# A change to a kernel

A Trainium2 kernel in raw Bass. Each change is traced through the code before it is run; then its result is given, and at the end why.

## The inputs

From the reference program:

~~~python
D_MODEL = 1024
BATCH = 1
SEQ = 256
DEPTH = 2
N_EVEN = (DEPTH + 1) // 2
N_ODD = DEPTH // 2
A_WIDTH = D_MODEL // 2
A_GROUP = 128
A_GROUPS = A_WIDTH // A_GROUP
A_CHUNK = 128
LN_EPS = 1e-5
B_WIDTH = D_MODEL // 2
B_HEAD = 64
B_HEADS = B_WIDTH // B_HEAD
LORA_W = 64
LORA_A = 64
LORA_G = 128
GN_EPS = 64e-5
SHIFT_W = 3 * B_WIDTH + LORA_W + LORA_A + LORA_G
EVEN_IN = 2 * A_WIDTH + SHIFT_W
C_HEAD = 64
C_HEADS = D_MODEL // C_HEAD
C_PATTERNS = ((128, 1), (512, 4), (2048, 16))
Q_BLOCK = 128
NEG_INF = -1e30
D_FF = 2816
CONV_WIDTH = 3
RMS_EPS = 1e-6
N_EVEN_2 = (DEPTH + 1) // 2
N_ODD_2 = DEPTH // 2
N_SUB = 3
FFN_RES = 0.5
D_FF_2 = ((8 * D_MODEL // 3 + 127) // 128) * 128
POOL_WINDOWS = (2, 4, 8, 16)
POOL_GROUPS = len(POOL_WINDOWS)
POOL_DIM = D_MODEL // 2
POOL_GROUP_DIM = POOL_DIM // POOL_GROUPS
D_SSM = D_MODEL
SSD_HEADDIM = 64
SSD_HEADS = D_SSM // SSD_HEADDIM
SSD_GROUPS = 2
D_STATE = 128
CONV_K = 4
CONV_DIM = D_SSM + 2 * SSD_GROUPS * D_STATE
def setup_inputs(seed=0):
    out = dict(first_inputs(seed))
    for name, value in second_inputs(seed + 1).items():
        if name != "x":
            out[name + "_2"] = value
    for name, value in third_inputs(seed + 2).items():
        if name != "x":
            out[name + "_3"] = value
    return out
def setup_inputs(seed=0):
    import zlib
    import numpy as np
    out = dict(_drawn_inputs(seed))
    spreads = {}
    factors = {'ev_ln_g': 5.213,
     'ev_ln_b': 4.75,
     'ev_b_s': 3.521,
     'ev_w2': 6.523,
     'ev_a0': 2.914,
     'ev_k_k': 8.0,
     'ev_k_a': 6.025,
     'ev_gn_g': 6.441,
     'ev_gn_b': 5.47,
     'od_norm': 8.0,
     'pool_scale_2': 5.388,
     'ssd_conv_b_2': 6.823,
     'ssd_d_2': 6.97,
     'ssd_norm_g_2': 3.486,
     'mla_q_norm_g_2': 8.0,
     'mla_kv_norm_g_2': 7.605,
     'gla_out_norm_3': 3.205,
     'conv_b_3': 4.033}
    for name, (base, spread) in spreads.items():
        noise = np.random.default_rng([zlib.crc32(name.encode()), seed]).standard_normal(out[name].shape)
        drawn = base * np.exp(spread * noise) if base else spread * noise
        out[name] = jnp.asarray(drawn.astype(out[name].dtype))
    for name, factor in factors.items():
        out[name] = (out[name] * factor).astype(out[name].dtype)
    return out
~~~

## The kernel

This version passes the check below. Parts that the changes do not touch are left out, as marked.

~~~python
from contextlib import ExitStack
import numpy as np
import concourse.bass as bass
from concourse import mybir
F32 = mybir.dt.float32
F32R = mybir.dt.float32r
I32 = mybir.dt.int32
ALU = mybir.AluOpType
ACT = mybir.ActivationFunctionType
P = 128
T = 256
NCH = T // P
D = 1024
KD = D // P
DFF = 2816
KF = DFF // P
TILES = 16
UNIT = TILES * P
SLOTS = 3
HALF_E = float(np.exp(-0.5))
# ... lines 21 to 27 left out
STAGES = ['ev', 'ffn0', 'dil', 'ffn1', 'fin1', 'ffn2', 'ssd', 'ffn3', 'ffn4', 'mla', 'ffn5', 'fin2', 'gla', 'ffn6', 'fin3']
BASE = {}
UNITS = 0
# ... lines 31 to 57 left out
def shape_constants():
# ... lines 59 to 69 left out
    pair = lev[:, 0].T
    out["ev"] = np.concatenate([pair, lev[:, 1:].reshape(P, -1), lev[:, 0]], 1)
    out["ev_mid"] = np.concatenate([s <= t, s < t], 1).astype(int) - (s <= 63)
    tt, kk = np.arange(T)[:, None], np.arange(T)[None, :]
# ... lines 74 to 88 left out
    out["ssd"] = np.concatenate([np.tile(cnt, (P, 1)), sel.reshape(P, -1)], 1)
# ... lines 90 to 99 left out
class Steps:
# ... lines 101 to 107 left out
    def at(self, name):
        return self.known[name] if self.known is not None else 1
def three_blocks(nc, dram, out, counts):
    S = Steps(counts)
    stack = ExitStack()
    with stack:
        def sb(name, shape, dt=F32):
            return stack.enter_context(nc.sbuf_tensor(name, shape, dt))
        def sem(name):
            return stack.enter_context(nc.semaphore(name))
        ring = sb("ring", [P, SLOTS, UNIT])
# ... lines 119 to 128 stand in the diff
        const = sb("const", [P, NCONST])
        mod = sb("mod", [P, 144])
# ... lines 131 to 148 stand in the diff
        lo_ready = [sem(f"lo_ready{i}") for i in range(SLOTS)]
        z_free = sem("z_free")
        taps_done, silu_done, g_done = sem("taps_done"), sem("silu_done"), sem("g_done")
        ghi_done, glo_done = sem("ghi_done"), sem("glo_done")
# ... lines 153 to 158 left out
        def after(name):
            return steps[name.split(":")[0]], S.at(name)
        def step(name):
            S.mark(name)
            return steps[name.split(":")[0]], 1
# ... lines 164 to 180 left out
            return v.rearrange(f"p ({' '.join(names)}) -> p {' '.join(names)}", **dict(zip(names[1:], shape[1:])))
        ones, ident, blk64, tri = C("ones"), C("ident"), C("blk64"), C("tri", 256)
        eps_at = {e: const[:, CCOL["eps"] + j:CCOL["eps"] + j + 1] for e, j in EPS_COL.items()}
        order = [n for n, _, _ in STREAM]
# ... lines 185 to 190 stand in the diff
            n += count[name] if kind[name] == "A" else 22 if name in conv_ffns else 0
        nconv = {"ffn0": 0, "ffn1": 1, "ffn6": 2}
        def hi(act, n, i=0):
            if not isinstance(i, int) or n < UNITS:
                act.wait_ge(w_full[n % SLOTS], 16 * (n // SLOTS + 1) + i * 16)
                if n >= SLOTS:
                    act.wait_ge(unit_done, n - SLOTS + 1 + i * 3)
                act.activation(w_hi[:, n % SLOTS], ring[:, n % SLOTS], ACT.Copy).then_inc(hi_ready, 1)
        def lo(dve, n, i=0):
            if not isinstance(i, int) or n < UNITS:
                dve.wait_ge(hi_ready, n + 1 + i * 3)
                dve.tensor_tensor(w_lo[:, n % SLOTS], ring[:, n % SLOTS], w_hi[:, n % SLOTS],
                                  ALU.subtract).then_inc(lo_ready[n % SLOTS], 1)
        def lo_half(dve, n, half):
# ... lines 205 to 209 left out
            if half == 1:
                done.then_inc(lo_ready[n % SLOTS], 1)
        def product(pe, o, w, a_hi, a_lo, first, last, **kw):
            pe.matmul(o, w[0], a_hi, start=first, stop=False, **kw)
            pe.matmul(o, w[0], a_lo, start=False, stop=False, **kw)
            return pe.matmul(o, w[1], a_hi, start=False, stop=last, **kw)
        def a_unit(pe, n, bank, i=0, blocks=2, ks=KD, parts=None):
            pe.wait_ge(lo_ready[n % SLOTS], n // SLOTS + 1 + i)
            s = n % SLOTS
            if parts:
                for k in range(ks):
                    pe.wait_ge(*after(f"act:{parts}.hi{k}"))
                    for b in range(2):
                        c, o = (2 * k + b) * P, ps[bank][:, b * T:(b + 1) * T]
                        pe.matmul(o, w_hi[:, s, c:c + P], h_hi[:, k], start=b == 0 and k == 0, stop=False,
                                  skip_group_check=True)
                        pe.matmul(o, w_lo[:, s, c:c + P], h_hi[:, k], start=False, stop=False, skip_group_check=True)
                for k in range(ks):
                    if k % 2 == 0:
                        pe.wait_ge(*after(f"dve:{parts}.lo{k // 2}"))
                    for b in range(2):
                        c, o = (2 * k + b) * P, ps[bank][:, b * T:(b + 1) * T]
                        done = pe.matmul(o, w_hi[:, s, c:c + P], h_lo[:, k], start=False, stop=b == 1 and k == ks - 1,
                                         skip_group_check=True)
            for b in range(0 if parts else blocks):
                for k in range(ks):
                    c = (2 * k + b) * P
                    done = product(pe, ps[bank][:, b * T:(b + 1) * T], (w_hi[:, s, c:c + P], w_lo[:, s, c:c + P]),
                                   h_hi[:, k], h_lo[:, k], k == 0, k == ks - 1)
            done.then_inc(unit_done, 1)
        def a_unit_by_token(pe, n, bank):
            pe.wait_ge(lo_ready[n % SLOTS], n // SLOTS + 1)
            s = n % SLOTS
            for c in range(NCH):
                o = ps[bank][:, c * T:(c + 1) * T]
                for k in range(KD):
                    t = slice(c * P, (c + 1) * P)
                    wh, wl = w_hi[:, s, k * T:(k + 1) * T], w_lo[:, s, k * T:(k + 1) * T]
                    pe.matmul(o, h_hi[:, k, t], wh, start=k == 0, stop=False)
                    pe.matmul(o, h_lo[:, k, t], wh, start=False, stop=False)
                    done = pe.matmul(o, h_hi[:, k, t], wl, start=False, stop=k == KD - 1)
            done.then_inc(unit_done, 1)
        def b_unit(pe, n, i, a_hi, a_lo, first, last, tag=None):
            pe.wait_ge(lo_ready[n % SLOTS], n // SLOTS + 1 + i)
# ... lines 254 to 267 stand in the diff
            norm_act_squares(act, tag, src, kb, eps, ready, dst)
            if between:
                between()
# ... lines 271 to 286 stand in the diff
                act.wait_ge(*after(f"dve:{tag}.h{k}"))
                src, dest = hf[:, dst + k], h_hi[:, dst + k]
                done = act.activation(dest, src, ACT.Copy) if shift is None else \
                    act.activation(dest, src, ACT.Identity, bias=shift(k))
# ... lines 291 to 311 stand in the diff
                                         scalar=gain(k), in1=rstd_over, op0=ALU.mult,
                                         op1=ALU.mult).then_inc(*step(f"dve:{tag}.h{k}"))
            for q in range(kb // 2 if split else 0):
                dve.wait_ge(*after(f"act:{tag}.hi{2 * q + 1}"))
                k = dst + 2 * q
                if shift is None:
                    done = dve.tensor_tensor(h_lo[:, k:k + 2], hf[:, k:k + 2], h_hi[:, k:k + 2], ALU.subtract)
                else:
                    for j in range(2):
                        done = dve.scalar_tensor_tensor(out=h_lo[:, k + j], in0=hf[:, k + j], scalar=shift(k + j),
# ... lines 322 to 339 stand in the diff
        def b_stage_pe(pe, name, waits, tag, shift=0):
            for l in range(count[name]):
                if waits[l]:
                    pe.wait_ge(*after(waits[l]))
                far = 2 * l >= KD
                end = l == count[name] - 1
                b_unit(pe, BASE[name] + l, 0, lambda kk: e_hi[:, 2 * l + kk - KD] if far else h_hi[:, (2 * l + kk + shift) % KD],
                       lambda kk: e_lo[:, 2 * l + kk - KD] if far else h_lo[:, (2 * l + kk + shift) % KD],
                       l == 0, end, tag if end else None)
        def between_of(s):
            n = last_unit[s] + (1 if s.startswith("ffn") else 2)
            return n if n < UNITS else None
        def b_stage_act(act, name, owed=0):
            for l in range(count[name] - owed):
                hi(act, BASE[name] + l + SLOTS)
        def b_stage_dve(dve, name, owed=0):
# ... lines 356 to 385 left out
        def a_stage_act(act, name, off, ch, tok=None, by_token=0, half_last=False, behind={}):
            b = BASE[name]
            def one(n, i):
                act.wait_ge(unit_done, n + 1 + i * 3)
# ... lines 390 to 393 left out
            if half_last:
                n = b + ch - 1
                act.wait_ge(unit_done, n + 1)
# ... lines 397 to 399 left out
            for l in range(ch, ch + by_token):
                act.wait_ge(unit_done, b + l + 1)
# ... lines 402 to 418 left out
        def mod_dve(dve, f, j, i):
# ... lines 420 to 424 left out
            if j == 1:
                dve.wait_ge(m_done, 2 * FFN_TURNS * f + 2 + i * 2)
                dve.tensor_tensor(mod[:, bass.ds(36 * f + i * 4, 4)], m_sum[:],
                                  vec[:, bass.ds(VCOL["mod_b_2"] + 36 * f + i * 4, 4)], ALU.add).then_inc(m_part, 1)
# ... lines 429 to 447 left out
        def ffn_pe(pe, name, parts):
# ... lines 449 to 455 left out
                        pe.wait_ge(g_done, 22 * f + m - 1 + i * 2)
                a_unit(pe, n, m % 2, i, parts=parts if m == 0 else None)
            def down(j, n, i):
                pe.wait_ge(glo_done, 22 * f + 2 * j + 2 + i * 2)
                b_unit(pe, n, i, lambda kk: g_hi[:, 2 * j + kk] if isinstance(i, int) else g_hi[:, 2 * j + kk + 2 * i],
                       lambda kk: g_lo[:, 2 * j + kk] if isinstance(i, int) else g_lo[:, 2 * j + kk + 2 * i],
                       j == 0, j == 10, name if j == 10 else None)
            ffn_order(pe, name, up, down)
        def ffn_act(act, name):
            f = int(name[3:])
            conv = name in conv_ffns
            def up(m, n, i):
                e = m % 2
                act.wait_ge(unit_done, n + 1 + i * 3)
                if conv:
# ... lines 471 to 474 left out
                    for half in range(2):
                        done = act.activation(acc[:, e, half], ps[e][:, half * T:(half + 1) * T], ACT.Identity,
                                              scale=vat("fcw" + name[3:], 88 + 22 * half + m + i * 2),
# ... lines 478 to 488 left out
                dst = g_hi[:, m] if isinstance(i, int) else g_hi[:, m + 2 * i]
                act.activation(dst, gf[:, e], ACT.Copy).then_inc(ghi_done, 1)
                if m == KF - 1:
                    hi(act, n + SLOTS)
            def down(j, n, i):
                if j < 10:
                    hi(act, n + SLOTS, i)
                if j == 0 and name in ("ffn0", "ffn3"):
                    act.wait_ge(load_sem("c"), 16 if name == "ffn0" else 32)
                    act.activation(m_cs, m_cs, ACT.Silu).then_inc(*step(f"act:{name}.c"))
            ffn_order(act, name, up, down)
        def ffn_dve(dve, name):
            f = int(name[3:])
            conv = name in conv_ffns
            def up(m, n, i):
                e = m % 2
                if conv:
# ... lines 506 to 508 left out
                    for half in range(2):
                        dve.scalar_tensor_tensor(out=acc[:, e, half, 1:T], in0=zs[:, e, half, 0:T - 1],
                                                 scalar=vat("fcw" + name[3:], 44 + 22 * half + m + i * 2),
                                                 in1=acc[:, e, half, 1:T], op0=ALU.mult,
                                                 op1=ALU.add).then_inc(taps_done, 1)
                    for half in range(2):
                        dve.wait_ge(taps_done, k + half + 1 + i * 8)
                        dve.scalar_tensor_tensor(out=acc[:, e, half, 2:T], in0=zs[:, e, half, 0:T - 2],
                                                 scalar=vat("fcw" + name[3:], 22 * half + m + i * 2),
                                                 in1=acc[:, e, half, 2:T], op0=ALU.mult,
                                                 op1=ALU.add).then_inc(taps_done, 1)
                if m % 2 == 0:
                    lo(dve, n + SLOTS, i)
                dve.wait_ge(silu_done, 22 * f + m + 1 + i * 2)
                if 22 * f + m >= 2:
                    dve.wait_ge(glo_done, 22 * f + m - 1 + i * 2)
# ... lines 525 to 527 left out
                dve.tensor_tensor(gf[:, e], val, sil[:, e], ALU.mult).then_inc(g_done, 1)
                if m % 2 == 1 and m < KF - 1:
                    lo(dve, n + SLOTS, i)
                if name in MODS and not isinstance(i, int):
# ... lines 532 to 538 stand in the diff
                    mod_gains(dve, MODS[name] // 2)
            ffn_order(dve, name, up, down)
        def ffn_pool(pool, name):
            f = int(name[3:])
            def up(m, n, i):
                pool.wait_ge(ghi_done, 22 * f + m + 1 + i * 2)
# ... lines 545 to 555 stand in the diff
        raw_of = {b: 4 + j for j, b in enumerate(ORDER)}
        EV_UNITS = 11
        ev_pm = carve(EB, 14, T)
        ev_xc = carve(EW, 4, T)
# ... lines 560 to 606 left out
            s = load_sem("ev")
# ... lines 608 to 613 left out
        def ev_pool(pool):
            pool.wait_ge(load_sem("ev"), 96)
            pool.tensor_tensor(ev_ws, ev_ws, by_block(tri[:, 0:P], 4), ALU.mult).then_inc(*step("pool:ev.ws"))
# ... lines 617 to 626 left out
        def ev_pe_early(pe):
            raw, pm = ev_raw, ev_pm
            for l in range(EV_UNITS):
# ... lines 630 to 634 left out
                if l == 5:
                    pe.wait_ge(*after("act:ev.sq"))
# ... lines 637 to 640 left out
                    pe.wait_ge(load_sem("ev"), 96)
# ... lines 642 to 824 left out
        def ev_act_early(act):
            raw, pm = ev_raw, ev_pm
            for l in range(EV_UNITS):
# ... lines 828 to 858 left out
                if l == 8:
# ... lines 860 to 863 left out
                    for b in range(4):
                        done = act.activation(ev_e1[:, b].rearrange("p c e t -> p (c e t)"), ps[3 + b][:], ACT.Exp,
                                              scale=-HALF_E)
# ... lines 867 to 973 left out
        def ev_dve(dve):
# ... lines 975 to 994 left out
            for m in range(16):
# ... lines 996 to 1001 left out
                dve.tensor_tensor(ev_m4[m // 8][:, m % 8].rearrange("p (f e) t -> p f e t", f=2),
                                  bank(6 + m % 2, 2, 2, P), tri2.unsqueeze(1).broadcast_to([P, 2, 2, P]), ALU.mult).then_inc(*step(f"dve:ev.m4_{m}"))
# ... lines 1004 to 1016 left out
            for l in range(6):
                for g in range(4):
                    dve.wait_ge(*after(f"pe:ev.xx{l}_{g}"))
# ... lines 1020 to 1026 left out
                    done.then_inc(*step(f"dve:ev.xx{l + 1}_{g}"))
# ... lines 1028 to 1050 left out
            dve.reciprocal(hroot[:, 1], hroot[:, 0]).then_inc(*step("dve:ev.ors"))
            dve.wait_ge(*after("pe:ev.oover"))
            for j in range(2):
# ... lines 1054 to 1061 left out
                dve.tensor_tensor(ev_oc[:, s], ev_oc[:, s], ev_bonus[:, s], ALU.add).then_inc(*step(f"dve:ev.ob{j}"))
                dve.wait_ge(*after(f"dve:ev.ob{j}"))
                dve.tensor_tensor(ev_yb[:, s], ev_oc[:, s], ev_g[:, s], ALU.mult).then_inc(*step(f"dve:ev.yb{j}"))
            for j in range(2):
                dve.wait_ge(*after(f"act:ev.ybhi{j}"))
                dve.tensor_tensor(h_lo[:, 4 + 2 * j:6 + 2 * j], ev_yb[:, 2 * j:2 * j + 2], h_hi[:, 4 + 2 * j:6 + 2 * j],
                                  ALU.subtract).then_inc(*step(f"dve:ev.yblo{j}"))
# ... lines 1069 to 1093 left out
        last_unit = dict(ffn_last)
        for a, b in (("ev", "ev_out"), ("dil", "od_out"), ("ssd", "ab_out"), ("mla", "mla_o"), ("gla", "mix_out")):
            if b in BASE:
                last_unit[a] = BASE[b] + count[b] - 1
        mixers = {
            "pe": {}, "act": {}, "dve": {}, "pool": {},
        }
        def source_ready(i):
# ... lines 1102 to 1108 stand in the diff
            b_stage_pe(pe, "ev_out", ["dve:ev.yalo", None, "dve:ev.yblo0", "dve:ev.yblo1"], "ev")
        def ev_all_act(act):
            ev_act_early(act)
            ev_act(act)
            b_stage_act(act, "ev_out", owed=1)
        def ev_all_dve(dve):
            ev_dve_early(dve)
            ev_dve(dve)
            b_stage_dve(dve, "ev_out", owed=2)
# ... lines 1118 to 1121 left out
        def att_pe(pe, a):
# ... lines 1123 to 1125 left out
            for k in range(n + 3):
                if k < n:
                    if k >= 2:
                        pe.wait_ge(*after(f"dve:{t}.max{k - 2}"))
                    pair = (2 * k, 2 * k + 1)
                    terms = [a["terms"](h) for h in pair]
                    last = len(terms[0]) - 1
# ... lines 1133 to 1140 left out
                if m >= 0:
                    pe.wait_ge(*after(f"act:{t}.pt{m}"))
                    if m % 2 == 0 and m >= 4:
                        pe.wait_ge(*after(f"dve:{t}.lo{m // 2 - 2}"))
# ... lines 1145 to 1164 left out
        def att_act(act, a):
            t, n = a["tag"], a["heads"] // 2
            for k in range(1, n + 4):
# ... lines 1168 to 1185 left out
                if m >= 0 and m % 2 == 1:
                    j = m // 2
                    act.wait_ge(*after(f"pe:{t}.o{m}"))
                    act.activation(h_hi[:, 2 * j:2 * j + 2], bank(6 + j % 2, 2, T), ACT.Copy).then_inc(*step(f"act:{t}.hi{j}"))
        def att_dve(dve, a):
            t, n = a["tag"], a["heads"] // 2
            for k in range(n + 3):
                if k < n:
# ... lines 1194 to 1196 left out
                    for h in (2 * k, 2 * k + 1):
                        for c in range(NCH):
                            done = dve.tensor_tensor_reduce(out=att_rows(a, h, c), in0=scores_of(h)[c], in1=a["bias"](h, c),
                                                            scale=1.0, scalar=-3e38, op0=ALU.add, op1=ALU.max,
# ... lines 1201 to 1206 left out
                if 0 <= m < n:
                    pair = slice(2 * m, 2 * m + 2)
                    dve.wait_ge(*after(f"act:{t}.e{m}"))
                    dve.reciprocal(a["st"][:, 3, pair], a["st"][:, 2, pair]).then_inc(*step(f"dve:{t}.r{m}"))
# ... lines 1211 to 1217 left out
                if m >= 0 and m % 2 == 1:
                    j = m // 2
                    dve.wait_ge(*after(f"act:{t}.hi{j}"))
                    dve.tensor_tensor(h_lo[:, 2 * j:2 * j + 2], bank(6 + j % 2, 2, T), h_hi[:, 2 * j:2 * j + 2],
                                      ALU.subtract).then_inc(*step(f"dve:{t}.lo{j}"))
# ... lines 1223 to 1265 left out
        mla = {
            "tag": "mla.att", "heads": 16, "scale": float(1 / np.sqrt(96)),
            "terms": lambda h: [(head_rows(ml_q, h), head_rows(ml_k, h)),
                                (ml_q[32 * (h % 4):32 * (h % 4) + 32, 8 + h // 4],
                                 ml_in[32 * (h % 4):32 * (h % 4) + 32, 8])],
            "v": lambda h, s: ml_v[:, s, 64 * h:64 * h + 64],
# ... lines 1272 to 1274 left out
        def mla_pe(pe):
            for l in range(5):
                if l >= 3:
                    pe.wait_ge(z_free, zbase["mla_in"] + l - 2)
# ... lines 1279 to 1287 stand in the diff
                src = ml_in[:, 8] if j == 4 else ml_q[:, 8 + j]
                done = pe.matmul(bank(2 + j // 2, 2, T)[:, j % 2], ml_rot, src, start=True, stop=True)
            done.then_inc(*step("pe:mla.rot"))
            for w in ("act:mla.kv.hi1", "dve:mla.kv.lo0"):
                pe.wait_ge(*after(w))
            n = BASE["ukv"]
            pe.wait_ge(lo_ready[n % SLOTS], n // SLOTS + 1)
            for c in range(NCH):
                for half in range(2):
                    o = ps[6 * c + half][:]
                    for kk in range(2):
# ... lines 1299 to 1304 left out
            done.then_inc(unit_done, 1)
# ... lines 1306 to 1309 left out
        def mla_act(act):
            act.dma_start(ml_c, dram["c_mla"]).then_inc(load_sem("mla"), 16)
            act.dma_start(ml_pos.bitcast(I32), dram["pos"].partition_broadcast(P)).then_inc(load_sem("mla"), 16)
            def copy(l):
                w = 2 * T if l < 4 else T
                act.wait_ge(unit_done, BASE["mla_in"] + l + 1)
# ... lines 1316 to 1324 left out
            act.wait_ge(*after("dve:mla.q.rstd"))
# ... lines 1326 to 1330 left out
            act.activation(ml_cos, ml_ang, ACT.Sin, scale=0.5).then_inc(*step("act:mla.sin"))
            act.wait_ge(unit_done, BASE["ukv"] + 1)
# ... lines 1333 to 1336 left out
            act.wait_ge(unit_done, BASE["ukv"] + 2)
# ... lines 1338 to 1343 left out
            b_stage_act(act, "mla_o", owed=1)
        def mla_dve(dve):
            for l in range(3):
                lo(dve, BASE["mla_in"] + l + SLOTS)
            norm_dve_root(dve, "mla.q")
# ... lines 1349 to 1354 stand in the diff
            dve.wait_ge(*after("dve:mla.pos"))
            dve.tensor_scalar(ml_ang, ml_turn, ml_invf, None, ALU.mult).then_inc(*step("dve:mla.a0"))
            dve.wait_ge(*after("dve:mla.a0"))
            dve.tensor_scalar(ml_turn, ml_ang, float(1 / (2 * np.pi)), MAGIC, ALU.mult, ALU.add).then_inc(*step("dve:mla.t0"))
            dve.wait_ge(*after("dve:mla.t0"))
            dve.tensor_scalar(ml_turn, ml_turn, MAGIC, None, ALU.subtract).then_inc(*step("dve:mla.t1"))
            for j in range(3):
                dve.wait_ge(*after("dve:mla.t1" if j == 0 else f"dve:mla.a{j}"))
                dve.scalar_tensor_tensor(out=ml_ang, in0=ml_turn, scalar=-float(TWO_PI[j]), in1=ml_ang, op0=ALU.mult,
                                         op1=ALU.add).then_inc(*step(f"dve:mla.a{j + 1}"))
# ... lines 1365 to 1371 left out
            dve.tensor_scalar(ml_cos, ml_cos, -2.0, 1.0, ALU.mult, ALU.add).then_inc(*step("dve:mla.c1"))
# ... lines 1373 to 1383 left out
            dve.tensor_tensor(ml_in[:, 8], ml_in[:, 8], ml_t[:, 4], ALU.add).then_inc(*step("dve:mla.rope"))
# ... lines 1385 to 1412 left out
        def ssd_pool(pool):
            pool.wait_ge(load_sem("ssd"), 32)
# ... lines 1415 to 1423 left out
            for g in range(4):
                src = sd_pb if g % 2 else sd_pa
# ... lines 1426 to 1428 left out
            pool.tensor_tensor(sd_pd, sd_pd, sd_u, ALU.subtract).then_inc(*step("pool:ssd.d"))
# ... lines 1430 to 1469 left out
            pe.wait_ge(load_sem("ssd"), 32)
# ... lines 1471 to 1513 left out
            s = load_sem("ssd")
# ... lines 1515 to 1695 left out
        def gla_pe(pe):
# ... lines 1697 to 1704 left out
            def sums():
# ... lines 1706 to 1819 left out
        def gla_dve(dve):
# ... lines 1821 to 1825 left out
            def softplus():
                dve.wait_ge(*after("dve:gla.neg"))
                dve.wait_ge(*after("act:gla.ln"))
                dve.tensor_tensor(gl_sp, gl_sp, gl_tmp, ALU.add).then_inc(*step("dve:gla.sp"))
# ... lines 1830 to 1841 left out
            for b in range(8):
                if b % 2 == 0:
                    dve.wait_ge(*after(f"act:gla.gsq{b // 2}"))
                if b == 4:
                    dve.wait_ge(*after("act:gla.grms"))
                    dve.reciprocal(hroot[:, 1, 0:8], hroot[:, 0, 0:8]).then_inc(*step("dve:gla.grs"))
# ... lines 1848 to 1858 left out
            for h in range(4):
                s = slice(2 * h, 2 * h + 2)
                dve.wait_ge(*after(f"act:gla.ghi{h}"))
                dve.tensor_tensor(h_lo[:, s], gl_r[:, s], h_hi[:, s], ALU.subtract).then_inc(*step(f"dve:gla.glo{h}"))
            b_stage_dve(dve, "br_gla", owed=1)
            dve.wait_ge(*after("act:gla.gates"))
            for q in range(4):
                dve.wait_ge(*(after(f"pe:gla.a.b{q}") if q < 3 else (unit_done, BASE["br_gla"] + 4)))
# ... lines 1867 to 1872 left out
            for q in range(4):
                s = slice(2 * q, 2 * q + 2)
                dve.wait_ge(*(after(f"pe:gla.b.b{q}") if q < 3 else (unit_done, BASE["br_moba"] + 2)))
                dve.tensor_tensor(gl_gb[:, s], bank(2 + q, 2, T), gl_gb[:, s], ALU.mult).then_inc(*step(f"dve:gla.mb{q}"))
                dve.wait_ge(*after(f"dve:gla.mb{q}"))
                dve.tensor_tensor(gl_mixed[:, s], gl_mixed[:, s], gl_gb[:, s], ALU.add).then_inc(*step(f"dve:gla.mx{q}"))
            for q in range(4):
# ... lines 1880 to 1882 left out
                dve.tensor_tensor(h_lo[:, p:p + 2], gl_mixed[:, s], h_hi[:, p:p + 2], ALU.subtract).then_inc(*step(f"dve:gla.mlo{q}"))
# ... lines 1884 to 1887 left out
        with nc.Block() as block:
            @block.sync
            def _(sp):
                sp.dma_start(x[:], dram["x"].rearrange("p (k t) -> p k t", k=KD)).then_inc(x_in, 16)
                sp.dma_start(const[:], dram["const"]).then_inc(const_in, 16)
                sp.dma_start(vec[:], dram["vec"]).then_inc(vec_in, 16)
                for n in range(SLOTS):
                    sp.dma_start(ring[:, n], dram["weights"][n]).then_inc(w_full[n], 16)
                def units(n, end):
                    turns = (end - n) // 3
                    with sp.Fori(0, turns, 1) as i:
                        for j in range(3):
                            sp.wait_ge(lo_ready[(n + j) % SLOTS], (n + j) // SLOTS + i)
                            sp.dma_start(ring[:, (n + j) % SLOTS], dram["weights"][n + j + i * 3]).then_inc(
                                w_full[(n + j) % SLOTS], 16)
                    for m in range(n + 3 * turns, end):
                        sp.wait_ge(lo_ready[m % SLOTS], m // SLOTS)
                        sp.dma_start(ring[:, m % SLOTS], dram["weights"][m]).then_inc(w_full[m % SLOTS], 16)
                def mod_unit(f, j, i=0):
                    sp.dma_start(m_ring[:, j].rearrange("p b k -> p (b k)"),
                                 dram["modw"][2 * FFN_TURNS * f + j + i * 2]).then_inc(m_full[j], 16)
                at = SLOTS
                for s, f in MODS.items():
                    b = BASE[s]
# ... lines 1912 to 1918 stand in the diff
                        if f:
                            sp.wait_ge(m_done, 2 * FFN_TURNS * f)
                        mod_unit(f, j)
                    with sp.Fori(0, FFN_TURNS - 1, 1) as i:
                        for j in range(3):
                            n = b + 11 + j
                            sp.wait_ge(lo_ready[n % SLOTS], n // SLOTS + i)
                            sp.dma_start(ring[:, n % SLOTS], dram["weights"][n + i * 3]).then_inc(w_full[n % SLOTS], 16)
                            if j < 2:
                                sp.wait_ge(m_done, 2 * FFN_TURNS * f + j + 1 + i * 2)
                                mod_unit(f, j, i + 1)
                    at = b + 11 + 3 * (FFN_TURNS - 1)
                units(at, UNITS)
                last = STAGES[-1]
                if last.startswith("fin"):
# ... lines 1934 to 1940 stand in the diff
            @block.tensor
            def _(pe):
                pe.wait_ge(const_in, 16)
                for i, s in enumerate(STAGES):
                    norm_pe(pe, s, KD)
                    if s.startswith("ffn"):
                        ffn_pe(pe, s, s)
                    elif s in mixers["pe"]:
                        mixers["pe"][s](pe)
            @block.scalar
            def _(act):
                act.wait_ge(const_in, 16)
                owed = None
                for i, s in enumerate(STAGES):
# ... lines 1955 to 1958 left out
                    owed = None if s.startswith("fin") else last_unit[s] + SLOTS
# ... lines 1960 to 1966 left out
            def _(dve):
                dve.wait_ge(vec_in, 16)
                dve.tensor_scalar(omu[:], V("ev_mu", 0, 14), -1.0, 1.0, ALU.mult, ALU.add)
                dve.tensor_scalar(omka[:], V("ev_k_a", 0, 4), -1.0, 1.0, ALU.mult,
                                  ALU.add).then_inc(*step("dve:ev.omu"))
                owed = None
                lo(dve, 0)
                for i, s in enumerate(STAGES):
                    norm_dve(dve, s, x, KD, norm_of[s][0], shift=norm_of[s][1], split=not s.startswith("fin"),
                             to=x if s.startswith("fin") and s != "fin3" else None)
                    for n in ([1, 2] if i == 0 else [owed] if owed else []):
                        lo(dve, n)
                    owed = None if s.startswith("fin") else last_unit[s] + SLOTS
                    if s.startswith("ffn"):
                        ffn_dve(dve, s)
                    elif s in mixers["dve"]:
                        mixers["dve"][s](dve)
                    if not s.startswith("fin"):
                        residual_dve(dve, s, last_unit[s], norm_of[s][2], between_of(s))
# ... lines 1986 to 1993 stand in the diff
    return S.seen
def columns(v):
    return np.asarray(v).reshape(-1, P).T
def a_units(w):
# ... lines 1998 to 2000 left out
    return full.reshape(KD, P, n // 256, 256).transpose(2, 1, 0, 3).reshape(n // 256, P, UNIT)
# ... lines 2002 to 2014 left out
def lay_out(a):
# ... lines 2016 to 2045 left out
    def gla_in():
        w = a["w_in_3"][0]
        c = np.cumsum([0, 512, 512, 1024, 1024, 16, 512, 512, 512, 2048])
        qa, ka, va, ra, lr, qb, kb, vb, gates = (w[:, c[j]:c[j + 1]] for j in range(9))
# ... lines 2050 to 2057 left out
    for name, _, n in STREAM:
# ... lines 2059 to 2108 left out
    for _ in range(2):
# ... lines 2110 to 2117 left out
~~~

## The check

Each version is built for the chip and then run in the instruction-level simulator with its race detector on. The run must end, and the outputs must be finite and agree with the reference within bounds. A version can fail by a data race, a semaphore race, a deadlock, NaN or inf, wrong values, a read of memory that it has not written, or a refusal by the build. The simulator fills memory that was never written with NaN and refuses most reads of bytes that still belong to an earlier tile. The race detector takes semaphore waits and drains, with what follows from them, as order. Queue order serves between TensorE's matmuls and transposes, except in the row-tile case below; on another engine it does not order a compute instruction's write after an earlier compute instruction's read, whatever the distance. It also counts as data races, when nothing orders them, two engines on one PSUM bank and 32-partition quadrant, reads included; two matmuls from different row tiles of one tiling mode into one bank and quadrant; and two Pool instructions in which different Q7 cores both read or both write the same 16 partitions, the cores being counted from each operand's start partition. A wait on an engine's compute instruction covers its earlier compute instructions. Most reads of SBUF or PSUM bytes last written under another tensor's name are refused, padding included.

## Change 1, to the kernel above

~~~diff
--- before.py
+++ after.py
@@ -119,10 +119,9 @@
         w_hi = sb("w_hi", [P, SLOTS, UNIT], F32R)
         w_lo = sb("w_lo", [P, SLOTS, UNIT], F32R)
         x = sb("x", [P, KD, T])
-        h_hi = sb("h_hi", [P, KD, T], F32R)
-        h_lo = sb("h_lo", [P, KD, T], F32R)
         hf = sb("hf", [P, KD, T])
         root = sb("root", [P, 3])
+        rtok = sb("rtok", [P, 2])
         rms = sb("rms", [P, T])
         rstd = sb("rstd", [P, T])
         vec = sb("vec", [P, NVEC])
@@ -131,18 +130,21 @@
         modg = sb("modg", [P, 48])
         modr = sb("modr", [P, 48])
         mixed_size = 21504
+        sb("below_mix", [P, 768])
         with ExitStack() as over:
-            g_hi = over.enter_context(nc.sbuf_tensor("g_hi", [P, KF, T], F32R))
-            g_lo = over.enter_context(nc.sbuf_tensor("g_lo", [P, KF, T], F32R))
             zs = over.enter_context(nc.sbuf_tensor("zs", [P, 2, 2, T], F32))
             acc = over.enter_context(nc.sbuf_tensor("acc", [P, 2, 2, T], F32))
             sil = over.enter_context(nc.sbuf_tensor("sil", [P, 2, T], F32))
             gf = over.enter_context(nc.sbuf_tensor("gf", [P, 2, T], F32))
+            g_hi = over.enter_context(nc.sbuf_tensor("g_hi", [P, KF, T], F32R))
+            g_lo = over.enter_context(nc.sbuf_tensor("g_lo", [P, KF, T], F32R))
         with ExitStack() as over:
             over.enter_context(nc.sbuf_tensor("below", [P, mixed_size - 8 * T], F32))
             e_hi = over.enter_context(nc.sbuf_tensor("e_hi", [P, 4, T], F32R))
             e_lo = over.enter_context(nc.sbuf_tensor("e_lo", [P, 4, T], F32R))
         mix = sb("mix", [P, mixed_size])
+        h_hi = sb("h_hi", [P, KD, T], F32R)
+        h_lo = sb("h_lo", [P, KD, T], F32R)
         ps = [stack.enter_context(nc.psum_tensor(f"ps{i}", [P, 512], F32)) for i in range(8)]
         w_full = [sem(f"w_full{i}") for i in range(SLOTS)]
         hi_ready, unit_done = sem("hi_ready"), sem("unit_done")
@@ -185,6 +187,7 @@
         kind = {n: k for n, k, _ in STREAM}
         count = {n: c for n, _, c in STREAM}
         conv_ffns = ("ffn0", "ffn1", "ffn6")
+        dve_alone = ("ffn0", "ffn1")
         zbase, n = {}, 0
         for name in order:
             zbase[name] = n
@@ -254,14 +257,15 @@
             s = n % SLOTS
             tiles = [(kk, b) for kk in range(2) for b in range(8)]
             if tag:
-                tiles = [(kk, b) for q in range(4) for kk in range(2) for b in (2 * q, 2 * q + 1)]
+                tiles = [(kk, b) for q in range(3) for kk in range(2) for b in (2 * q, 2 * q + 1)]
+                tiles += [(0, 6), (1, 6), (0, 7), (1, 7)]
             for kk, b in tiles:
                 c = (8 * kk + b) * P
                 done = product(pe, ps[2 + b // 2][:, (b % 2) * T:(b % 2 + 1) * T],
                                (w_hi[:, s, c:c + P], w_lo[:, s, c:c + P]), a_hi(kk), a_lo(kk),
                                first and kk == 0 and b % 2 == 0, last and kk == 1 and b % 2 == 1,
                                skip_group_check=True)
-                if tag and kk == 1 and b in (1, 3, 5):
+                if tag and kk == 1 and b in (1, 3, 5, 6):
                     done.then_inc(*step(f"pe:{tag}.b{b // 2}"))
             done.then_inc(unit_done, 1)
         def norm_act(act, tag, src, kb, size, eps, ready, shift=None, dst=0, split=True, between=None):
@@ -271,16 +275,17 @@
             norm_act_root(act, tag, size, eps)
             if split:
                 norm_act_parts(act, tag, kb, shift, dst)
+        def square_tiles(tag, kb):
+            return [(0, 2), (2, 2), (4, 2), (6, 1), (7, 1)] if tag in STAGES else [(k, 2) for k in range(0, kb, 2)]
         def norm_act_squares(act, tag, src, kb, eps, ready, dst=0):
             act.activation(root[:, 2:3], eps_at[eps], ACT.Sqrt)
-            for q in range(kb // 2):
+            for q, (k, n) in enumerate(square_tiles(tag, kb)):
                 for w in ready(q):
                     act.wait_ge(*w)
-                act.activation(hf[:, dst + 2 * q:dst + 2 * q + 2], src[:, 2 * q:2 * q + 2],
-                               ACT.Square).then_inc(*step(f"act:{tag}.sq{q}"))
+                act.activation(hf[:, dst + k:dst + k + n], src[:, k:k + n], ACT.Square).then_inc(*step(f"act:{tag}.sq{q}"))
         def norm_act_root(act, tag, size, eps):
             act.wait_ge(*after(f"pe:{tag}.ss"))
-            act.activation(rms[:], ps[norm_banks(tag)[0]][:, 0:T], ACT.Sqrt, scale=1.0 / size,
+            act.activation(root[:, 0:2], ps[norm_banks(tag)[0]][:, 0:2], ACT.Sqrt, scale=1.0 / size,
                            bias=eps_at[eps]).then_inc(*step(f"act:{tag}.rms"))
         def norm_act_parts(act, tag, kb, shift=None, dst=0):
             for k in range(kb):
@@ -291,21 +296,57 @@
                 done.then_inc(*step(f"act:{tag}.hi{k}"))
         def norm_banks(tag):
             return (3, 5) if tag == "mla.kv" else (6, 7)
+        def norm_pool(pool, tag):
+            for q, (a, b) in enumerate(((0, 1), (2, 3), (0, 2), (4, 5))):
+                if q == 2:
+                    pool.wait_ge(*after(f"pool:{tag}.pair1"))
+                else:
+                    pool.wait_ge(*after(f"act:{tag}.sq{b // 2}"))
+                pool.tensor_tensor(hf[:, a], hf[:, a], hf[:, b], ALU.add).then_inc(*step(f"pool:{tag}.pair{q}"))
+        def keep_warm(pe, n):
+            for _ in range(n):
+                pe.matmul(ps[1][:, 0:T], ones, tri, start=True, stop=True)
         def norm_pe(pe, tag, kb, dst=0):
-            sums = ps[norm_banks(tag)[0]][:, 0:T]
+            if tag not in STAGES:
+                norm_pe_sums(pe, tag, kb, dst)
+                norm_pe_over(pe, tag)
+                return
+            sums = ps[norm_banks(tag)[0]]
+            for k, w in ((0, "pool:{}.pair2"), (4, "pool:{}.pair3"), (6, "act:{}.sq3"), (7, "act:{}.sq4")):
+                pe.wait_ge(*after(w.format(tag)))
+                for c in range(NCH):
+                    done = pe.matmul(sums[:, c:c + 1], hf[:, k, c * P:(c + 1) * P], ones[:, 0:1],
+                                     start=k == 0 and c == 0, stop=k == 7 and c == 1, skip_group_check=True)
+                if k == 0:
+                    keep_warm(pe, 1)
+            done.then_inc(*step(f"pe:{tag}.ss"))
+            keep_warm(pe, 1)
+            norm_pe_over(pe, tag)
+            keep_warm(pe, 2)
+        def norm_pe_sums(pe, tag, kb, dst=0):
+            sums = norm_banks(tag)[0]
             for k in range(kb):
                 if k % 2 == 0:
                     pe.wait_ge(*after(f"act:{tag}.sq{k // 2}"))
-                done = pe.matmul(sums, ones, hf[:, dst + k], start=k == 0, stop=k == kb - 1)
+                for c in range(NCH):
+                    done = pe.matmul(ps[sums][:, c:c + 1], hf[:, dst + k, c * P:(c + 1) * P], ones[:, 0:1],
+                                     start=k == 0 and c == 0, stop=k == kb - 1 and c == 1, skip_group_check=True)
             done.then_inc(*step(f"pe:{tag}.ss"))
+        def norm_pe_over(pe, tag):
+            over = norm_banks(tag)[1]
+            pe.wait_ge(*after(f"dve:{tag}.rstd"))
+            for c in range(NCH):
+                done = pe.matmul(ps[over][:, c * P:(c + 1) * P], rtok[:, c:c + 1].broadcast_to([P, P]), ident,
+                                 start=True, stop=True)
+            done.then_inc(*step(f"pe:{tag}.over"))
         def norm_dve(dve, tag, src, kb, gain, shift=None, dst=0, split=True, to=None):
             norm_dve_root(dve, tag)
             norm_dve_parts(dve, tag, src, kb, gain, shift, dst, split, to)
         def norm_dve_root(dve, tag):
             dve.wait_ge(*after(f"act:{tag}.rms"))
-            dve.reciprocal(ps[norm_banks(tag)[1]][:, 0:T], rms[:]).then_inc(*step(f"dve:{tag}.rstd"))
+            dve.reciprocal(rtok[:], root[:, 0:2]).then_inc(*step(f"dve:{tag}.rstd"))
         def norm_dve_parts(dve, tag, src, kb, gain, shift=None, dst=0, split=True, to=None):
-            dve.wait_ge(*after(f"dve:{tag}.rstd"))
+            dve.wait_ge(*after(f"pe:{tag}.over"))
             rstd_over = ps[norm_banks(tag)[1]][:, 0:T]
             for k in range(kb):
                 dve.scalar_tensor_tensor(out=hf[:, dst + k] if to is None else to[:, k], in0=src[:, k],
@@ -322,18 +363,20 @@
                                                         in1=h_hi[:, k + j], op0=ALU.add, op1=ALU.subtract)
                 done.then_inc(*step(f"dve:{tag}.lo{q}"))
         def residual_dve(dve, tag, last_unit, factor=None, between=None):
-            for q in range(4):
+            for q, (k, n) in enumerate(square_tiles(tag, KD)):
                 if q == 1 and between is not None:
                     lo_half(dve, between, 0)
-                dve.wait_ge(*(after(f"pe:{tag}.b{q}") if q < 3 else (unit_done, last_unit + 1)))
-                if factor is None:
-                    done = dve.tensor_tensor(x[:, 2 * q:2 * q + 2], ps[2 + q][:].rearrange("p (a b) -> p a b", a=2),
-                                             x[:, 2 * q:2 * q + 2], ALU.add)
-                else:
-                    for b in range(2):
-                        done = dve.scalar_tensor_tensor(out=x[:, 2 * q + b], in0=ps[2 + q][:, b * T:(b + 1) * T],
-                                                        scalar=factor(2 * q + b), in1=x[:, 2 * q + b],
+                dve.wait_ge(*(after(f"pe:{tag}.b{q}") if q < 4 else (unit_done, last_unit + 1)))
+                for b in range(k, k + n):
+                    o = ps[2 + b // 2][:, (b % 2) * T:(b % 2 + 1) * T]
+                    if factor is None and n == 1:
+                        done = dve.tensor_tensor(x[:, b], o, x[:, b], ALU.add)
+                    elif factor is not None:
+                        done = dve.scalar_tensor_tensor(out=x[:, b], in0=o, scalar=factor(b), in1=x[:, b],
                                                         op0=ALU.mult, op1=ALU.add)
+                if factor is None and n == 2:
+                    done = dve.tensor_tensor(x[:, k:k + 2], ps[2 + q][:].rearrange("p (a b) -> p a b", a=2),
+                                             x[:, k:k + 2], ALU.add)
                 done.then_inc(*step(f"dve:{tag}.res{q}"))
             if between is not None:
                 lo_half(dve, between, 1)
@@ -532,7 +575,13 @@
                     mod_dve(dve, MODS[name], m - 4, i)
                 elif name in MODS and m >= KF - 2:
                     mod_dve(dve, MODS[name], m - KF + 2, FFN_TURNS - 1)
+                if name in dve_alone:
+                    dve.wait_ge(ghi_done, 22 * f + m + 1 + i * 2)
+                    dst, src = (g_lo[:, m], g_hi[:, m]) if isinstance(i, int) else (g_lo[:, m + 2 * i], g_hi[:, m + 2 * i])
+                    dve.tensor_tensor(dst, gf[:, e], src, ALU.subtract).then_inc(glo_done, 1)
             def down(j, n, i):
+                if name in dve_alone and j < 9:
+                    lo(dve, n + SLOTS, i)
                 if j == 0 and name in ("ffn0", "ffn3"):
                     dve.wait_ge(*after(f"act:{name}.c"))
                 if j == 10 and name in ("ffn1", "ffn3"):
@@ -545,11 +594,13 @@
                 dst, src = (g_lo[:, m], g_hi[:, m]) if isinstance(i, int) else (g_lo[:, m + 2 * i], g_hi[:, m + 2 * i])
                 pool.tensor_tensor(dst, gf[:, m % 2], src, ALU.subtract).then_inc(glo_done, 1)
             def down(j, n, i):
-                if j == 9 and n + SLOTS < UNITS:
-                    pool.wait_ge(lo_ready[(n + 2) % SLOTS], (n + 2) // SLOTS + 1)
-                if j < 10:
+                if j < 9:
                     lo(pool, n + SLOTS, i)
             ffn_order(pool, name, up, down)
+        def ffn_pool_owed(pool, n):
+            if n < UNITS:
+                pool.wait_ge(lo_ready[(n - 1) % SLOTS], (n - 1) // SLOTS + 1)
+                lo(pool, n)
         EB, EW = 5632, 9216
         ev_raw = carve(0, 22, T)
         ORDER = (12, 13, 4, 5, 6, 7, 0, 1, 2, 3, 8, 9, 10, 11)
@@ -1102,7 +1153,7 @@
             if i == 0:
                 return lambda q: [(x_in, 16), (vec_in, 16), (const_in, 16)]
             p = STAGES[i - 1]
-            return lambda q: [after(f"dve:{p}.h{2 * q + 1}") if p.startswith("fin") else after(f"dve:{p}.res{q}")]
+            return lambda q: [after(f"dve:{p}.h{(1, 3, 5, 6, 7)[q]}") if p.startswith("fin") else after(f"dve:{p}.res{q}")]
         def ev_all_pe(pe):
             ev_pe_early(pe)
             ev_pe(pe)
@@ -1279,9 +1330,9 @@
                 if l == 4:
                     norm_pe(pe, "mla.q", 6)
                 a_unit(pe, BASE["mla_in"] + l, l % 3, 0, blocks=2 if l < 4 else 1, parts="mla" if l == 0 else None)
-            norm_pe(pe, "mla.kv", 2, dst=6)
+            norm_pe_sums(pe, "mla.kv", 2, dst=6)
             a_stage_pe(pe, "uq", "mla.q", 6, ks=6)
-            pe.wait_ge(*after("dve:mla.kv.rstd"))
+            norm_pe_over(pe, "mla.kv")
             pe.wait_ge(z_free, zbase["uq"] + 6)
             pe.wait_ge(load_sem("mla"), 32)
             for j in range(5):
@@ -1349,6 +1400,7 @@
             lo(dve, BASE["mla_in"] + 3 + SLOTS)
             norm_dve_parts(dve, "mla.q", ml_in, 6, lambda k: V("mla_q_norm_g_2", k))
             lo(dve, BASE["mla_in"] + 4 + SLOTS)
+            dve.wait_ge(*after("pe:mla.q.over"))
             norm_dve_root(dve, "mla.kv")
             dve.wait_ge(load_sem("mla"), 32)
             dve.tensor_copy(ml_turn, ml_pos.bitcast(I32)).then_inc(*step("dve:mla.pos"))
@@ -1912,7 +1964,7 @@
                     if s in ("ffn0", "ffn3"):
                         units(at, b + 5)
                         at = b + 5
-                        sp.wait_ge(*after("dve:ev.res3" if s == "ffn0" else "dve:ssd.res3"))
+                        sp.wait_ge(*after("dve:ev.res4" if s == "ffn0" else "dve:ssd.res4"))
                         sp.dma_start(m_cs, dram["c"].partition_broadcast(P)).then_inc(load_sem("c"), 16)
                     units(at, b + 11)
                     for j in range(2):
@@ -1934,7 +1986,7 @@
                     sp.wait_ge(*after(f"dve:{last}.h7"))
                     src = hf if last == "fin3" else x
                 else:
-                    sp.wait_ge(*after(f"dve:{last}.res3"))
+                    sp.wait_ge(*after(f"dve:{last}.res4"))
                     src = x
                 sp.dma_start(out, src[:].rearrange("p k t -> p (k t)")).then_inc(stored, 16)
                 sp.wait_ge(stored, 16)
@@ -1986,8 +2038,15 @@
             @block.gpsimd
             def _(pool):
                 pool.wait_ge(const_in, 16)
+                owed = None
                 for s in STAGES:
+                    norm_pool(pool, s)
+                    if owed and not s.startswith("fin"):
+                        ffn_pool_owed(pool, owed)
+                        owed = None
                     if s.startswith("ffn"):
+                        owed = last_unit[s] + 2
+                    if s.startswith("ffn") and s not in dve_alone:
                         ffn_pool(pool, s)
                     elif s in mixers["pool"]:
                         mixers["pool"][s](pool)
~~~

### Trace

1. Hunks in order.
 - Memory: `h_hi`, `h_lo` move behind `mix`; `rtok` [P,2] and `below_mix` [P,768] are new; `zs, acc, sil, gf` now precede `g_hi, g_lo` in the overlay.
 - `dve_alone = ("ffn0", "ffn1")`.
 - `b_unit`: tile order of the tagged unit, and a new step `b3` after tile 6.
 - Norm on ACT: `square_tiles` gives five squares for stages; `Sqrt` goes to `root[:, 0:2]` from bank 6 (3 for mla.kv).
 - `norm_pool` (pairs in `hf`), `keep_warm` (bank 1), `norm_pe` sums in two columns, `norm_pe_over` into bank 7 (5).
 - `norm_dve_root` writes `rtok`; the parts wait on `pe:{tag}.over`.
 - `residual_dve`: five pieces, banks 2 to 5.
 - FFN: DVE does `g_lo` and the down `lo` in ffn0 and ffn1; Pool's last `lo` is deferred to `ffn_pool_owed`.
 - `source_ready`, mla PE and DVE order, SP waits `res3` to `res4`, Pool stage loop.

2. Memory. The overlay holds 3072 + 2·22·256 = 14336 words, the same total as before, below `mixed_size` 21504. `below_mix` stands before both overlays, so they and `mix` still start together. Growth is 8 + 3072 bytes; NVEC and NCONST are left out, so no total can be formed. `rtok` is written by `dve.reciprocal(rtok[:], root[:, 0:2])` before PE reads it behind `dve:{tag}.rstd`. `root[:, 0:2]` is written by ACT first. No unwritten read here.

3. Squares and pairs. For a stage, sq0 = tiles 0,1; sq1 = 2,3; sq2 = 4,5; sq3 = 6; sq4 = 7. Pool: q0 waits sq0, hf0 += hf1; q1 waits sq1, hf2 += hf3; q2 waits pair1, which covers pair0, hf0 += hf2; q3 waits sq2, hf4 += hf5. PE then takes k = 0, 4, 6, 7 behind pair2, pair3, sq3, sq4. All eight tiles are summed once. mla.q (kb 6) gives three squares and mla.kv one, read by `norm_pe_sums` with `sq{k // 2}`. Does DVE overwrite hf1 while Pool reads it? DVE waits `pe:{tag}.over`, and PE waited on pair2 and pair3. Closed.

4. Sums and broadcast. `matmul(sums[:, c:c + 1], hf[:, k, c*P:...], ones[:, 0:1])` gives per-token sums on 128 partitions. Only k = 0, c = 0 starts: by the Trainium skill's PSUM page, `first_mm` clears the whole 2 KiB bank's bits, so column 1's first matmul finds a clear bit and overwrites. The values are right. `over`: the product of `rtok[:, c]` broadcast and `ident` gives out[m, n] = rtok[n, c], which is the reciprocal root of token cP+n on every partition. The second `start=True` in that bank clears bits and leaves finished data alone.

5. `keep_warm` writes bank 1. Can a reader of the previous stage still be there? The first one follows `pool:{}.pair2`, hence sq1, hence `dve:{p}.res1`; all earlier ACT and DVE work is covered. Later users of bank 1 wait on later PE work, as far as printed. Closed on the printed lines.

6. `b_unit` with a tag. The order is (0,0),(0,1),(1,0),(1,1) for q = 0, likewise q = 1, 2, then `tiles += [(0, 6), (1, 6), (0, 7), (1, 7)]`. Output is `ps[2 + b // 2][:, (b % 2) * T:...]`. Steps fire at kk = 1 for b = 1, 3, 5, 6: names b0, b1, b2, b3 (6 // 2 = 3). Tile 6 goes to ps[5] columns 0 to 255, tile 7 to ps[5] columns 256 to 511: one bank, all four quadrants.

7. `residual_dve` by hand, tag "ev". q = 0: wait b0, tiles 0,1, ps[2], and PE has gone on to ps[3]. q = 1: b1, ps[3], while PE is on ps[4]. q = 2: b2, ps[4], while PE is on ps[5]. q = 3: (k, n) = (6, 1), wait `after(f"pe:{tag}.b{q}")` = b3, then DVE reads `o = ps[2 + 6 // 2][:, 0:T]`, which is ps[5]. q = 4: wait `unit_done`, tile 7, also ps[5].

8. Question: at q = 3, is PE out of ps[5]? After the matmul that carries b3, the queue holds (0,7) and (1,7), six matmuls into ps[5][:, 256:512], before `done.then_inc(unit_done, 1)`. DVE has waited only for b3, which covers PE work up to (1,6). PE does not wait for `dve:{tag}.res3` before (0,7); inside `b_unit` the only wait is on `lo_ready` at the top. So the DVE read and six PE writes of one bank and the same quadrants are unordered. Disjoint columns do not help: the Trainium skill's PSUM page says that a different address in the same bank and quadrant still collides. The check counts this as a data race, reads included. Before the change the last wait for q = 3 was `unit_done`, after both tiles of ps[5]. The suspicion stands.

9. Is it conditional? `factor` is not relevant: both the `tensor_tensor` and the `scalar_tensor_tensor` branch read ps[5] at q = 3. The DVE `lo_half` for `between` comes at q = 1 and creates no wait on (1,7). Every stage other than a fin has this residual, the first being ev through `b_stage_pe(pe, "ev_out", ...)` with tag "ev" on the last unit.

10. FFN remainder. Down j = 9 of an FFN is unit last−1, so its `lo` target is last+2, which `ffn_pool_owed` takes after `lo_ready` for last+1, the `between` unit of the residual. ffn0 and ffn1: DVE waits `ghi_done` 22f+m+1 before g_lo, and the wait on `glo_done` 22f+m−1 guards `gf`. Each engine walks the same unit order, so DVE waiting on PE's down j, which needs glo 22f+2j+2 from earlier ups, makes no cycle. Closed.

11. mla. `norm_pe_over(pe, "mla.kv")` now follows all of `uq`; the DVE parts for mla.kv wait for it. Whether the remaining uq `lo` calls stand before those parts is in lines left out, so nothing is concluded. `rtok` reuse for mla.kv is guarded by `dve.wait_ge(*after("pe:mla.q.over"))`.

12. Weighing. The one fault established is the bank conflict on ps[5] between DVE's res3 read of tile 6 and PE's tile 7 matmuls; it holds on every schedule, as no semaphore relates the two, and is met already at the end of stage ev. The unseen order in mla comes much later. The forecast is a data race report, a PSUM bank conflict.

Verdict before the run: it fails with a data race (chance of passing: 4 in 100).

### Result

The version failed with a data race.

~~~text
PsumBankConflict: PSUM bank conflict (core 0): DVE READ(ps5) and the earlier PE WRITE(ps5) both use PSUM bank 5, partitions 0-31, and nothing orders them: the earlier instruction is PE instruction #1282 and engine DVE is only synchronized with PE instructions through #1276.
Prior Instruction I-2109 :  PE Matmult out=[dt.float32@ps5_set+256:[[512, 128], [1, 256]]] in=[dt.float32r@h_hi_set+1792:[[2048, 128], [1, 256]], dt.float32r@w_lo_set+6016:[[6144, 128], [1, 128]]] start_tensor_calc=False stop_tensor_calc=True tile_size=(128, 128) tile_position=(0, 0)  update:S[unit_done]++1
Current Instruction I-13365 : DVE TensorTensor wait:S[pe_steps]>=98 out=[dt.float32@x_set+1536:[[2048, 128], [1, 256]]] in=[dt.float32@ps5_set:[[512, 128], [1, 256]], dt.float32@x_set+1536:[[2048, 128], [1, 256]]] op=AluOpType.add  update:S[dve_steps]++1
~~~

## Trying a fix

Step 8 found this. PE #1282 is the sixth of the six matmuls after `b3`: it carries `unit_done` and writes `ps5` from column 256. DVE's `pe_steps` >= 98 covers only #1276, then it reads `ps5` columns 0 to 255. The q = 3 read has to wait for `unit_done`.

~~~diff
--- before.py
+++ after.py
@@ -367,5 +367,5 @@
                 if q == 1 and between is not None:
                     lo_half(dve, between, 0)
-                dve.wait_ge(*(after(f"pe:{tag}.b{q}") if q < 4 else (unit_done, last_unit + 1)))
+                dve.wait_ge(*(after(f"pe:{tag}.b{q}") if q < 3 else (unit_done, last_unit + 1)))
                 for b in range(k, k + n):
                     o = ps[2 + b // 2][:, (b % 2) * T:(b % 2 + 1) * T]
~~~

Both reads of `ps[5]` now follow the last matmul of the unit, in every stage with a residual, while the five residual and square pieces stay. After `b3` PE waits for nothing before `unit_done`, so no cycle arises, and no step count or space changes; `b3` merely has no waiter. What remains is a second fault hidden behind this one, such as the `mla.kv` order, where `norm_pe_over` follows `uq` and the DVE lines are left out. Chance of passing: 82 in 100.

The patched version passed the check.

The pass confirms that the later wait orders both `ps[5]` reads. It proves no hunk alone and was not run on a chip. The patch cures the fault. It gives up tile 6's overlap with tile 7's matmuls; the finer pieces stay and `b3` is idle. "The q = 3 read has to wait for `unit_done`" is too strong: PE could wait for `dve:{tag}.res3` before (0, 7), or tile 7 could use another bank.

## Why change 1 failed

The deciding rule is in the check and in the Trainium skill's PSUM page: two engines on one PSUM bank and 32-partition quadrant need an order between them, reads included, whichever columns they use. Before the change, the q = 3 piece took tiles 6 and 7 together behind `unit_done`, so no matmul of that unit was left. By that page a chip run is harmed where the accesses overlap in time: `PSUM_COLLISION` and wrong read data (not run).

The trace in hindsight. The forecast was right. Step 8 decided it, and steps 6 and 7 laid out the banks and signals. Step 5 derives `dve:{p}.res1` from sq1, which is false after a fin, where the square waits for `dve:{p}.h3`, and in the first stage, where it waits for the loads; the verdict does not turn on this. Step 9 says that `lo_half` creates no wait on (1, 7), but most of its body is left out; the message bears the claim out for the reported pair. Step 10 rests on `ffn_order`, whose body is not printed, and step 11 leaves the mla order open. The failing run stopped at the bank conflict, so it settles neither; the patched version passed with those lines unchanged, which speaks for both in the simulator only.

To carry over. When a completion signal is moved earlier to let a reader start on part of a PSUM result, check that every matmul issued after the signal writes another bank, or at least other quadrants, or is ordered against the reader by some wait, on either side; other columns of the bank are not enough.
